# A change to a kernel

A Trainium2 kernel in raw Bass. Each change is traced through the code before it is run; then its result is given, and at the end why.

## The inputs

From the reference program:

~~~python
D_MODEL = 1024
BATCH = 1
SEQ = 256
DEPTH = 2
MIX_WIDTH = D_MODEL
GDN_HEADS = 4
GDN_HEAD_DIM = 128
GDN_WIDTH = GDN_HEADS * GDN_HEAD_DIM
GDN_CONV = 4
GDN_CHUNK = 64
NSA_HEADS = 8
NSA_KV_HEADS = 2
NSA_HEAD_DIM = 64
NSA_WIDTH = NSA_HEADS * NSA_HEAD_DIM
NSA_KV_WIDTH = NSA_KV_HEADS * NSA_HEAD_DIM
CMP_LEN = 32
CMP_STRIDE = 16
CMP_HIDDEN = 2 * NSA_HEAD_DIM
SEL_BLOCK = 64
N_SELECT = 16
WINDOW = 512
Q_BLOCK = 128
ROPE_THETA = 500000.0
ROT_DIM = NSA_HEAD_DIM // 4
D_FF = 2816
N_ADA = 9
NORM_EPS = 1e-6
IN_SIZES = (3 * GDN_WIDTH, GDN_WIDTH, GDN_HEADS, GDN_HEADS,
            NSA_WIDTH, NSA_KV_WIDTH, NSA_KV_WIDTH, NSA_KV_WIDTH,
            NSA_KV_WIDTH, NSA_KV_WIDTH, NSA_KV_WIDTH, 3 * NSA_HEADS)
IN_WIDTH = sum(IN_SIZES)
N_MIXERS = 2
N_META = 16
BLOCK = 128
EPS = 1e-6
NEG_INF = -1e30
FOX_HEADS = 16
FOX_HEAD_DIM = D_MODEL // FOX_HEADS
FOX_IN = 3 * D_MODEL + FOX_HEADS
FOX_FORGET_BIAS = 2.0
HG_HEADS = 8
HG_KEY_DIM = 128
N_GROUPS = 4
TOP_K = 2
def setup_inputs(seed=0):
    out = dict(first_inputs(seed))
    for name, value in second_inputs(seed + 1).items():
        if name != "x":
            out[name + "_2"] = value
    return out
def setup_inputs(seed=0):
    import zlib
    import numpy as np
    out = dict(_drawn_inputs(seed))
    spreads = {}
    factors = {'norm_g': 2.789,
     'gdn_norm_g': 5.031,
     'cmp_pe_k': 4.696,
     'nsa_norm_g': 4.081,
     'fox_norm_2': 3.613,
     'fox_b_f_2': 2.75,
     'fox_q_norm_2': 4.021,
     'fox_k_norm_2': 7.068,
     'hg_norm_2': 3.996,
     'hg_b_f_2': 64.0,
     'hg_lb_logits_2': 2.976,
     'hg_o_norm_2': 14.468,
     'moe_b_grp_2': 23.765,
     'moe_b_rt_2': 16.221,
     'moe_norm_2': 6.003}
    for name, (base, spread) in spreads.items():
        noise = np.random.default_rng([zlib.crc32(name.encode()), seed]).standard_normal(out[name].shape)
        drawn = base * np.exp(spread * noise) if base else spread * noise
        out[name] = jnp.asarray(drawn.astype(out[name].dtype))
    for name, factor in factors.items():
        out[name] = (out[name] * factor).astype(out[name].dtype)
    return out
~~~

## The kernel

This version passes the check below. Parts that the changes do not touch are left out, as marked.

~~~python
from contextlib import ExitStack
import numpy as np
import concourse.bass as bass
from concourse import mybir
P = 128
D = 1024
KC = D // P
T1 = 256
META = 16
T2 = T1 + META
DEPTH = 2
NADA = 9 * D // P
# ... lines 13 to 15 left out
NE = 32
# ... lines 17 to 19 left out
FOXH, FOXD = 16, 64
HGH = 8
NCMP = 15
ROT = 16
LEVELS = 7
RING = 8
COLS = 256
SLAB = KC * COLS
NEG = -1e30
KT2 = ((0, META), (META, P), (META + P, P))
# ... lines 30 to 32 left out
HI_RING = 6
# ... lines 34 to 38 left out
def layout(items):
    at, out = 0, {}
    for name, width in items:
        out[name] = (at, width)
# ... lines 43 to 49 stand in the diff
                    ("kg", 1), ("hg_g", KC), ("hg_bf", KC), ("hg_lb", 2 * KC), ("hg_og", 1),
                    ("moe_g", 2 * KC), ("a_log", DEPTH * GH), ("dt", DEPTH * GH), ("moe_b", DEPTH * 36),
                    ("fox_bf_row", FOXH), ("w2k", DEPTH * 64), ("w2v", DEPTH * 64), ("pek", DEPTH * 16),
                    ("pev", DEPTH * 16), ("wf", KC * FOXH), ("wr", DEPTH * KC * 36)])
# ... lines 54 to 60 left out
    for at, layer, first in (((0, 0), 0, ADA_PART), ((0, 1), 1, 0), ((1, 0), 1, ADA_PART)):
# ... lines 62 to 71 left out
    for st in stages:
# ... lines 73 to 97 left out
                out += [("edown", st[1], e, h, "pe") for h in range(2)]
    return out
def nth_slab(st, slab, n):
# ... lines 101 to 106 stand in the diff
    for s in plan:
        if s[0] == "gate":
            out.append(("up_done", count["up_done"] + 2))
            continue
        if s[0] == "up":
            name, n = "up_done", 2
        elif s[0] == "eup":
            name, n = "xu", s[3]
            if n == 0:
                out.append((name, count[name] + 1))
# ... lines 117 to 122 stand in the diff
            name, n = ("ada_rows" if s[3] == "pe" else "ada_acc"), 1
            count["ada_acc"] += s[3] == "pe"
        else:
            name, n = "proj_done", slab_jobs(s)
        count[name] += n
# ... lines 128 to 132 left out
def stage_jobs(st):
    out = []
    if st[0] == "mix":
        out += [("qkv", c, c // 2, c % 2 * P, "act") for c in range(12)]
        out += [("z", c, 6 + c // 2, c % 2 * P, "act") for c in range(4)]
        out += [("nq", c, 8 + c // 2, c % 2 * P, "act") for c in range(4)]
        out += [("nk", 0, 10, 0, "act"), ("vc", 0, 10, P, "act")]
        for i, slab in ((1, 11), (2, 12)):
            out += [("nk", i, slab, 0, "act")] + [("vtok", (i - 1, t), slab, P, "dve") for t in range(2)]
        out += [("gba", t, 13, 0, "dve") for t in range(2)]
        out += [("cmp", c, 14 + c, 0, "act") for c in range(2)]
        out += [("out", c, 16 + c // 2, c % 2 * P, "dve") for c in range(KC)]
    elif st[0] == "fox":
        out += [("fq", c, c // 2, c % 2 * P, "dve") for c in range(2 * KC)]
        out += [("fv", (i, t), 8 + i, 0, "act") for i in range(4) for t in range(3)]
# ... lines 148 to 155 stand in the diff
    jobs, read, n = [], [], {"act": 0, "dve": 0}
    for st in stages:
        for j in stage_jobs(st):
            n[j[4]] += 1
            jobs.append(j)
# ... lines 161 to 166 left out
    for st in stages:
# ... lines 168 to 173 left out
        elif st[0] in ("mix", "fox", "hg"):
# ... lines 175 to 185 left out
def slab_array(s, a):
    k = s[0]
    part = lambda w, i, at=0: rows(w[:, at + i * COLS:at + (i + 1) * COLS], KC)
# ... lines 189 to 211 left out
    if k == "eup":
        w = a["moe_w_up_2"][s[1], s[2]][s[4] * 512:(s[4] + 1) * 512]
        return rows(np.concatenate([w[:, s[3] * STEP:(s[3] + 1) * STEP], w[:, 512 + s[3] * STEP:512 + (s[3] + 1) * STEP]],
                                   axis=1), 4)
# ... lines 216 to 239 left out
    return np.ascontiguousarray(np.concatenate([parts[n] for n in VEC], axis=1))
def const_pack():
# ... lines 242 to 245 left out
    rope = np.zeros((P, P))
    for p in range(P):
        if p % 64 < 8:
            rope[p + 8, p] = -1.0
        elif p % 64 < 16:
            rope[p - 8, p] = 1.0
    out["rope"] = rope
# ... lines 253 to 259 stand in the diff
    out["invf"] = np.where(d < ROT, inv, 0.0)[:, None]
    out["eps"] = np.full((P, 1), 1e-6)
    out["rev"] = np.broadcast_to(PER_GROUP - np.arange(PER_GROUP)[None], (P, PER_GROUP))
    out["sel"] = (r % 32 == 0)[:, None]
    out["iota"] = np.broadcast_to(np.arange(SLOTS)[None], (P, SLOTS))
    out["slot_id"] = r[:, None] % W + W * np.arange(NE)[None]
    return np.ascontiguousarray(np.concatenate([np.asarray(out[n], np.float32) for n in CONST], axis=1))
# ... lines 267 to 278 left out
class Marks:
# ... lines 280 to 286 left out
    def value(self, engine, key):
        return self.noted[engine][key] if self.noted else 1
def build(nc, ap, stages, marks):
    plan = slab_plan(stages)
    free = releases(plan)
    with ExitStack() as ctx:
        sb = lambda name, shape, dt=F32: ctx.enter_context(nc.sbuf_tensor(name, shape, dt))
# ... lines 294 to 303 left out
        sil = sb("sil", [P, 2, T2])
# ... lines 305 to 313 left out
        ps = ctx.enter_context(nc.psum_tensor("ps", [P, 8, 512], F32))
        col = lambda name, i=0, n=1: vec[:, VEC[name][0] + i:VEC[name][0] + i + n]
        cst = lambda name, i=0, n=P: const[:, CONST[name][0] + i:CONST[name][0] + i + n]
        ident, ones, upper = cst("ident"), cst("ones"), cst("upper")
        eps = cst("eps", 0, 1)
        def view(at, *shape, whole=arena):
            n = int(np.prod(shape))
            v = whole[:, at:at + n]
            if len(shape) == 1:
                return v
            names = "abcd"[:len(shape)]
            return v.rearrange(f"p ({' '.join(names)}) -> p {' '.join(names)}", **dict(zip(names, shape)))
# ... lines 326 to 346 left out
        def _(sp):
# ... lines 348 to 352 left out
            def load(i):
                if i >= RING:
                    name, value = free[i - RING]
                    sp.wait_ge(s[name], value)
# ... lines 357 to 360 left out
            name, value = x_written(stages)[-1]
            sp.wait_ge(s[name], value)
            sp.dma_start(ap["outT"].rearrange("p (k n) -> p k n", k=KC), x[:, :, META:T2]).then_inc(s["out_done"], 16)
            sp.wait_ge(s["out_done"], 16)
        def stepper(engine, l=None, path="sparse"):
            eng = {"pe": nc.tensor, "act": nc.scalar, "dve": nc.vector}[engine]
            name = (lambda e: e + "_step") if l is None else (lambda e: f"{path}_{e}{l}")
            def mark(ins, *key):
                marks.put(name(engine), key)
                ins.then_inc(s[name(engine)], 1)
            def await_(other, *key):
                eng.wait_ge(s[name(other)], marks.value(name(other), key))
            return mark, await_
        jobs, job_read = job_table(stages)
        written = x_written(stages)
        bank = lambda i, n=512: ps[:, i, 0:n]
# ... lines 377 to 380 left out
        VB, KBE, KD, DECT, LL, QE, TT, OT, NW, STATE, VN = (11300, 12324, 13348, 14372, 15396, 16420, 17444, 18468,
                                                           19492, 20004, 20516)
        ATT = DECT
        FQ, FK, FV, LF, CQ, NCUM = 0, 2176, 4352, 7424, 7568, 7616
        PB, PT, RTMP, STAT = (11300, 12388, 13924, 14500)
        OACC = 14600
# ... lines 387 to 397 left out
        before = lambda q, e: sum(j[4] == e for j in jobs[:job_at[q]])
        act_before = lambda q: before(q, "act")
# ... lines 400 to 405 left out
        def attn_operands(st, br, i, j):
# ... lines 407 to 412 left out
            if br == 0:
                vv = [[(0, NCMP, view(VCMP, 2, 64)[0:NCMP, e])] for e in range(2)]
                return nqk[:, j], view(KCMP, NCMP), vv, KT1, NCMP
            vals = view(VT, 2, 2, P)
            vv = [[(k0, kn, vals[0:kn, br - 1, t, 64 * e:64 * e + 64]) for t, (k0, kn) in enumerate(KT1[:i + 1])]
                  for e in range(2)]
            return nqk[:, j], nqk[:, 4 + br], vv, KT1, sum(KT1[i])
# ... lines 420 to 425 stand in the diff
                                                                        15520, 16032, 17056, 17600)
        HTLO = 18144
        LG, SEL, GOH, GCAND, GEXP, EL, ECAND, EL2, TOP1, TOP2 = (RT, RT + 108, RT + 236, RT + 248, RT + 260, RT + 272,
                                                                RT + 296, RT + 368, RT + 320, RT + 344)
        GMAX, GIDX, EMAX1, EIDX1, EMAX2, EIDX2, GSUM, PAIR, GDEN = (RT + 204 + 3 * i for i in range(9))
        POSQ, SLOT, SLQ, GATE = GBC, RT + 392, RT + 398, RT + 404
# ... lines 432 to 441 left out
        part = lambda at, *shape: view(at, *shape, whole=arena_parts)
# ... lines 443 to 477 left out
        def _(pe):
            trip = [None]
            def w(name, value, per_trip):
                pe.wait_ge(s[name], value if trip[0] is None else trip[0] * per_trip + value)
# ... lines 482 to 484 left out
            mark, await_ = stepper("pe")
            def run_jobs(q, st, lo, hi, slab, job, rhs=h, h_at=None, behind=False):
                n = T1 if st[0] == "mix" else T2
# ... lines 488 to 494 stand in the diff
                                pe.wait_ge(s["ada_col"], shares_before(q))
# ... lines 496 to 503 stand in the diff
                        pe_col = "pev" if idx else "pek"
                        for i2 in range(16):
                            nc.tensor.matmul(ps[:, b, 0:2 * NCMP], wt[:, i2, :], kc2[:, idx, :, 2 * i2:2 * i2 + 225:16],
                                             start=(i2 == 0), stop=(i2 == 15))
                        for i2 in range(16):
                            mm = nc.tensor.matmul(ps[:, b, 64:65], wt[:, i2, :], col(pe_col, st[1] * 16 + i2),
                                                  start=(i2 == 0), stop=(i2 == 15))
                    elif kind in ("vtok", "gba", "fv", "hv"):
                        t = idx if kind == "gba" else idx[1]
                        at, size = (KT1 if st[0] == "mix" else KT2)[t]
                        width = {"vtok": P, "gba": 32}.get(kind, COLS)
                        if kind == "gba":
                            wt = ring[:, nth_slab(st, slab, sl) % RING, 0:KC * 32].rearrange("p (k n) -> p k n", k=KC)
                        for k in range(KC):
                            mm = nc.tensor.matmul(ps[0:size, b, 0:width], rhs[:, k, at:at + size],
                                                  wt[:, k, c0:c0 + width], start=(k == 0), stop=(k == KC - 1))
                    else:
                        for k in range(KC):
                            if h_at and i == 0:
                                pe.wait_ge(s[h_at[0]], h_at[1] + k + 1)
                            mm = nc.tensor.matmul(bank(b, n), wt[:, k, c0:c0 + P], rhs[:, k, 0:n],
                                                  start=(k == 0), stop=(k == KC - 1))
                    mm.then_inc(s["proj_done"], 1)
                    if behind:
                        ss_behind(q + 1, idx)
            def gdn(q, l):
# ... lines 530 to 538 left out
                name, value = job_read[proj_end(q) - 1]
# ... lines 540 to 599 left out
                kbe, vb, kd = view(KBE, 8, P), view(VB, 8, P), view(KD, 8, P)
                nw, vn, st1, att, qe = view(NW, 4, P), hid_v, view(STATE, 4, P), view(ATT, 8, P), view(QE, 8, P)
                for t in range(2):
                    await_("dve", q, "u", LEVELS - 1, t)
# ... lines 604 to 638 left out
                    mm = nc.tensor.matmul(ps[:, 4 + j // 2, j % 2 * T1:j % 2 * T1 + T1], cst("rope"), nqk[:, j],
                                          start=True, stop=True)
                    if j % 2 or j == 6:
                        mark(mm, q, "rot", j // 2)
            def nsa_compressed(q, l):
                hc = view(HC, 2, 2 * NCMP)
                pe.wait_ge(s["proj_act"], act_before(q) + 26)
# ... lines 646 to 704 left out
            def turn_outputs(q, st):
# ... lines 706 to 708 left out
                for i, (at, qn) in enumerate(tiles):
                    for j in range(0, chunks, 4):
# ... lines 711 to 713 left out
                        for c in range(4):
                            src = view(OACC, len(tiles), chunks * P)[0:qn, i, (j + c) * P:(j + c + 1) * P]
# ... lines 716 to 727 left out
            def fox_forget(q):
# ... lines 729 to 735 left out
                lf = view(LF, 3, FOXH)
                await_("dve", q, "lf", 2)
                for t, (at, size) in enumerate(KT2):
                    for u in range(t + 1):
                        un = KT2[u][1]
                        m = (upper if u == t else ones)[0:un, 0:size]
                        mm = nc.tensor.matmul(ps[0:size, 4 + t, 0:FOXH], m, lf[0:un, u], start=(u == 0), stop=(u == t))
                    mark(mm, q, "cq", t)
                for t, (at, size) in enumerate(KT2):
                    for u in range(t + 1):
                        un = KT2[u][1]
# ... lines 747 to 776 stand in the diff
                            await_("dve", q, "hst", t - 1)
# ... lines 778 to 784 stand in the diff
                        await_("dve", q, "hst", t - 1)
                        await_("act", q, "ho", t - 1)
                    for i in range(HGH):
                        o = ps[:, 6 + i // 4, i % 4 * P:i % 4 * P + n]
                        mm = nc.tensor.matmul(o, hv[0:n, t, i * P:(i + 1) * P], sc[0:n, i, 0:n], start=True,
# ... lines 790 to 793 left out
                    if t < 2:
                        await_("act", q, "hkdt", t)
# ... lines 796 to 841 left out
            def slot_rows(q):
                await_("dve", q, "gates")
                for t, (at, size) in enumerate(KT2):
                    for v, c in enumerate((SLQ, SLQ + 1, GATE, GATE + 1)):
                        value = view(c + 2 * t, 1)[0:size].to_broadcast([size, P])
# ... lines 847 to 918 left out
            def route(q, l, h_at):
                wr = col("wr", l * KC * 36, KC * 36).rearrange("p (k n) -> p k n", k=KC)
                for k in range(KC):
                    pe.wait_ge(s["h_mul"], h_at + k + 1)
# ... lines 923 to 1049 left out
            def up_split(t, i, n, first=False, h_at=None):
                for f in range(2):
# ... lines 1052 to 1054 left out
                    for j in range(2):
# ... lines 1056 to 1059 left out
                        for k in range(KC):
                            if h_at is not None and f == 0 and j == 0:
                                pe.wait_ge(s["h_lo"], h_at + k + 1)
# ... lines 1063 to 1080 left out
            for q, st in enumerate(stages):
# ... lines 1082 to 1116 left out
                elif st[0] == "mix":
                    job = job_at[q]
                    run_jobs(q, st, 0, 30, slab, job, h_at=("h_ready", n_ready - KC))
                    pe.wait_ge(s["proj_act"], act_before(q) + 24)
# ... lines 1121 to 1138 left out
                elif st[0] == "fox":
# ... lines 1140 to 1143 left out
                    pe.wait_ge(s["proj_act"], act_before(q) + 12)
# ... lines 1145 to 1148 left out
                    turn_outputs(q, st)
                    await_("act", q, "y_att", 5)
                    run_jobs(q, st, 28, 36, slab, job, behind=True)
# ... lines 1152 to 1160 stand in the diff
                elif st[0] == "moe":
                    moe_pe(q, st[1], slab, n_mul - KC)
                    slab += 6 * NE
        @block.scalar
        def _(act):
            chain = [0]
            trip = [None]
            def w(name, value, per_trip):
                act.wait_ge(s[name], value if trip[0] is None else trip[0] * per_trip + value)
# ... lines 1170 to 1173 left out
            def split_hi(i):
                m = split_at[i]
                slab_here(act, i)
                if m >= HI_RING:
                    name, value = free[split_slabs[m - HI_RING]]
                    act.wait_ge(s[name], value)
                nc.scalar.copy(hi_slab(i), slab_view(i)).then_inc(s["w_hi"], 1)
            mark, await_ = stepper("act")
            def take(j):
                act.wait_ge(s["proj_done"], j + 1)
# ... lines 1184 to 1253 left out
            def nsa_blocks(q, l, job):
                kc2, nqk = view(KC2, 2, 2, T1), view(NQK, 7, T1)
                await_("dve", q, "roped", 2)
                act.wait_ge(s["proj_act"], act_before(q) + 22)
# ... lines 1258 to 1262 left out
            def attention(q, st):
# ... lines 1264 to 1266 left out
                scale = 0.125 if st[0] == "mix" else 1.0
# ... lines 1268 to 1277 left out
                def copy(n):
                    br, i, j = units[n]
                    _, _, vv, tiles, keys = attn_operands(st, br, i, j)
                    qn = tiles[i][1]
                    await_("pe", q, "turn", n)
                    if n >= 2:
                        await_("pe", q, "pv", n - 2)
                    for e in range(2):
                        c = 0
                        if vv[e][0][1] < P:
                            kn = vv[e][0][1]
                            ins = nc.scalar.copy(pt[0:kn, n % 2, e, 0:qn], ps[0:kn, 4 + e, 0:qn])
                            c = 1
                        if c < len(vv[e]):
                            m = len(vv[e])
                            ins = nc.scalar.copy(pt[:, n % 2, e, c * P:m * P], ps[:, 4 + e, c * P:m * P])
                    mark(ins, q, "pt", n)
# ... lines 1295 to 1305 left out
            def take_outputs(q, st):
# ... lines 1307 to 1309 left out
                for i, (at, qn) in enumerate(tiles):
                    for j in range(0, chunks, 4):
                        await_("pe", q, "y_att", n)
                        first = (4 if st[0] == "mix" else 0) + j
                        src = ps[:, n % 4, :].rearrange("p (a n) -> p a n", a=4)[:, :, 0:qn]
# ... lines 1315 to 1337 left out
            def value_in(q, job, i):
                idx = stage_jobs(("fox",))[i][1]
                act.wait_ge(s["proj_done"], job + i + 1)
                size = KT2[idx[1]][1]
                nc.scalar.copy(view(FV, 3, D)[0:size, idx[1], idx[0] * COLS:(idx[0] + 1) * COLS],
                               ps[0:size, (job + i) % 4, 0:COLS]).then_inc(s["proj_act"], 1)
            def fox_forget(q):
# ... lines 1345 to 1352 left out
                mark(nc.scalar.activation(view(NCUM, T2)[0:FOXH], ps[0:FOXH, 7, 0:T2], ACT.Copy, scale=-1.0), q, "ncum")
            def hg_act(q, job, st):
                hq, hk, hb, hgt = view(HQ, KC, T2), view(HK, KC, T2), view(HB, KC, T2), view(HG, KC, T2)
# ... lines 1356 to 1371 stand in the diff
                        ins = nc.scalar.activation(hk[:, idx - KC], src, ACT.Sigmoid, bias=col("hg_bf", idx - KC))
# ... lines 1373 to 1399 stand in the diff
                            await_("pe", q, "hst", t - 1)
                        for b in range(2):
# ... lines 1402 to 1412 stand in the diff
                for c in range(KC):
                    await_("pe", q, "hon", c)
                    mark(nc.scalar.activation(sq[:, c], bank(c % 4, T2), ACT.Ln, scale=1.0 / P, bias=eps), q, "hon0", c)
# ... lines 1416 to 1468 left out
            def dense_act(q, l):
                steps = 2 * NE
                mark2, await2 = stepper("act", l, "dense")
                def gates(e):
                    w(f"gb_ps{l}", e + 1, 4)
                    nc.scalar.copy(view(GBC, 2, T2)[:, e % 2], bank(6, T2)).then_inc(s[f"gb_ready{l}"], 1)
                def step(k):
# ... lines 1476 to 1479 left out
                    for f in range(2):
# ... lines 1481 to 1487 left out
                        nc.scalar.activation(sil[:, f, 0:T2], bank(f, T2), ACT.Silu).then_inc(s[f"d_silu{l}"], 1)
# ... lines 1489 to 1508 left out
            def norm_root(q, n_norm, n):
                name, value = written[q]
                nc.scalar.preload_act_table_set("natural_log_exp_and_others")
                for i in range(4):
                    act.wait_ge(s[name], value if name in ("moe_x", "x_in") else value - 6 + 2 * i)
# ... lines 1514 to 1517 left out
                nc.scalar.activation(rstd[:, 0:n], rstd[:, 0:n], ACT.Exp, scale=-0.5).then_inc(s["rstd_ready"], 1)
            def shifted(st, n_h, n, shift):
                for k in range(KC):
                    act.wait_ge(s["h_mul"], n_h + k + 1)
# ... lines 1522 to 1527 left out
            def silu(u, par, n):
                act.wait_ge(s["up_done"], u + 1)
                nc.scalar.activation(sil[:, par, 0:n], ps[:, u % 3, 0:n], ACT.Silu).then_inc(s["silu_done"], 1)
            act.wait_ge(s["consts"], 32)
            nc.scalar.activation(cond[:], col("c", 0, KC), ACT.Silu).then_inc(s["cond_ready"], 1)
# ... lines 1533 to 1536 left out
            for q, st in enumerate(stages):
                slab = slab_at[q]
                if st[0] == "ada":
                    norm_root(q + 1, 0, norm_of(stages[q + 1])[0])
                    for a in range(ADA_PART):
# ... lines 1542 to 1544 left out
                        nc.scalar.copy(acc[:, a % 4, :], ps[:, 4 + a % 2, 0:COLS]).then_inc(s["ada_acc"], 1)
                    continue
                n, scale, shift = norm_of(st)
# ... lines 1548 to 1572 left out
                elif st[0] == "mix":
                    job = job_at[q]
                    qi, zs, nqk = view(QI, 12, T1 + 3), view(ZS, 4, T1), view(NQK, 7, T1)
                    for i, (kind, idx, _, _, eng) in enumerate(stage_jobs(st)[:30]):
                        if eng != "act":
                            continue
                        act.wait_ge(s["proj_done"], job + i + 1)
                        src = bank((job + i) % 4, T1)
# ... lines 1581 to 1586 left out
                        ins.then_inc(s["proj_act"], 1)
# ... lines 1588 to 1590 left out
                    for c in range(2):
                        act.wait_ge(s["proj_done"], job + 31 + c)
# ... lines 1593 to 1595 left out
                        nc.scalar.activation(hc[:, c], ps[:, b, 0:2 * NCMP], ACT.Silu, bias=cb[:, c:c + 1])\
                            .then_inc(s["proj_act"], 1)
# ... lines 1598 to 1617 left out
        def _(dve):
# ... lines 1619 to 1631 left out
            def conv(q, l):
# ... lines 1633 to 1635 left out
                for g in range(3):
                    for tap in range(4):
                        for c in range(4 * g, 4 * g + 4):
                            tapw = col("conv", (4 * l + tap) * 12 + c)
                            src = qi[:, c, tap:tap + T1]
# ... lines 1641 to 1792 left out
            def nsa_rope(q, l):
                nqk, tmp = view(NQK, 7, T1), view(RTMP, 2, T1)
# ... lines 1795 to 1806 left out
            def attention(q, st):
                units = attn_units(st)
                pb, stat = view(PB, 2, 2, T2), view(STAT, 2, 3, 2)
                scale = 0.125 if st[0] == "mix" else 1.0
# ... lines 1811 to 1850 left out
                def output(n):
# ... lines 1852 to 1866 left out
                    for e in range(2):
                        o = oacc[0:qn, i, j * P + 64 * e:j * P + 64 * e + 64]
                        src = ps[0:qn, 6 + n % 2, 64 * e:64 * e + 64]
# ... lines 1870 to 1895 left out
            def fox_qk(q, job):
                for c in range(2 * KC):
                    dve.wait_ge(s["proj_done"], job + c + 1)
                    nc.vector.tensor_copy(fox_chunk(c), bank((job + c) % 4, T2)).then_inc(s["proj_dve"], 1)
# ... lines 1900 to 1906 left out
            def fox_forget(q):
                lf, a, b = view(LF, 3, FOXH), view(LF + 48, 3, FOXH), view(LF + 96, 3, FOXH)
# ... lines 1909 to 1922 left out
            def hg_dve(q, job):
                hq, hk, hb, hgt = view(HQ, KC, T2), view(HK, KC, T2), view(HB, KC, T2), view(HG, KC, T2)
# ... lines 1925 to 1937 left out
                for c in range(KC):
                    dve.wait_ge(s["proj_act"], act_before(q) + KC + c + 1)
                    mark(nc.vector.tensor_scalar(hb[:, c], hk[:, c], lbs[:, 3, c:c + 1], lbs[:, 2, c:c + 1],
                                                 ALU.mult, ALU.add), q, "hf", c)
                for c in range(KC):
                    await_("dve", q, "hf", c)
                    mark(nc.vector.tensor_scalar(hk[:, c], hb[:, c], -1.0, 1.0, ALU.mult, ALU.add), q, "hk", c)
                for t, (at, n) in enumerate(KT2):
                    for c in range(KC):
                        await_("act", q, "lf", c)
# ... lines 1948 to 1989 stand in the diff
                        for half in range(2):
# ... lines 1991 to 2003 stand in the diff
                            src = ps[:, 4 + i // 4, i % 4 * P:(i % 4 + 1) * P]
                            if t == 0:
                                ins = nc.vector.tensor_copy(stt[:, i], src)
# ... lines 2007 to 2012 left out
                ho = view(HO, KC, T2)
# ... lines 2014 to 2035 left out
            def sort_tokens(q, l):
# ... lines 2037 to 2044 left out
                await_("pe", q, "count")
# ... lines 2046 to 2069 left out
                pair, gate = view(PAIR, 3), view(GATE, 3, 2)
# ... lines 2071 to 2082 left out
            def sparse_dve(q, l):
                mark2, await2 = stepper("dve", l)
                sile, hte, hide = view(SILE, 2, 2 * P), view(HTE, 2, 2 * P), view(HIDE, 2, 2 * P)
                ge, tmp, rows4 = view(GE, 2, T2), view(GTMP, 2, T2), view(ROWS, 4, T2)
# ... lines 2087 to 2129 left out
            def first_of(q, name, values, top, cand, index, onehot, n):
                wide = lambda v: v.rearrange("p (t a) -> p t a", a=1).to_broadcast([P, 3, n])
# ... lines 2132 to 2138 left out
                mark(nc.vector.tensor_reduce(index, cand, X_AXIS, ALU.max), q, name + "idx")
                await_("dve", q, name + "idx")
# ... lines 2141 to 2175 left out
            def dense_dve(q, l):
# ... lines 2177 to 2211 left out
                gate, oh = view(GATE, 3, 2), view(OH, 3, 2, NE)
# ... lines 2213 to 2409 left out
~~~

## The check

Each version is built for the chip and then run in the instruction-level simulator with its race detector on. The run must end, and the outputs must be finite and agree with the reference within bounds. A version can fail by a data race, a semaphore race, a deadlock, NaN or inf, wrong values, a read of memory that it has not written, or a refusal by the build. The simulator fills memory that was never written with NaN and refuses most reads of bytes that still belong to an earlier tile.

## Change 1, to the kernel above

~~~diff
--- before.py
+++ after.py
@@ -43,7 +43,7 @@
         at += width
     return out, at
 CONST, NCONST = layout([("ident", P), ("ones", P), ("upper", P), ("negrow", T2), ("strict", P), ("blk64", P),
-                        ("rope", P), ("lev", LEVELS * P), ("levT", LEVELS * P), ("cneg", 2 * NCMP),
+                        ("rope", P), ("lev", LEVELS * P), ("near", 6 * 32), ("cneg", 2 * NCMP),
                         ("invf", 1), ("eps", 1), ("iota", SLOTS), ("slot_id", NE), ("sel", 1), ("rev", PER_GROUP)])
 VEC, NVEC = layout([("c", KC), ("ada_b", DEPTH * NADA), ("norm_g", DEPTH * 3 * KC), ("final_g", KC),
                     ("conv", DEPTH * 4 * 12), ("gdn_g", DEPTH), ("nsa_g", DEPTH), ("fox_g", KC), ("qg", 1),
@@ -101,6 +101,7 @@
     return slab + n + (min(n, ADA_PART) if st[0] == "mix" else 0)
 def slab_width(s):
     return KC * 32 if s[0] == "mixin" and s[2] == 13 else SLAB
+HG_LAST = tuple(range(2, 18, 2)) + (29, 30, 31, 32, 26, 28, 34, 36)
 def releases(plan):
     count = dict(up_done=0, y_done=0, ada_rows=0, ada_acc=0, proj_done=0, xu=0, xd=0)
     out = []
@@ -117,6 +118,10 @@
                 continue
         elif s[0] == "edown":
             name, n = "xd", 1
+        elif s[0] == "hgin":
+            out.append(("proj_done", count["proj_done"] + HG_LAST[s[1]]))
+            count["proj_done"] += HG_LAST[-1] if s[1] == 15 else 0
+            continue
         elif s[0] == "down":
             name, n = "y_done", KC
         elif s[0] == "ada":
@@ -148,8 +153,9 @@
         out += [("out", c, 12 + c // 2, c % 2 * P, "dve") for c in range(KC)]
     elif st[0] == "hg":
         out += [("hq", c, c // 2, c % 2 * P, "act") for c in range(2 * KC)]
-        out += [("hv", (i, t), 8 + i, 0, "act") for i in range(4) for t in range(3)]
-        out += [("hgate", c, 12 + c // 2, c % 2 * P, "act") for c in range(KC)]
+        value = lambda t: [("hv", (i, t), 8 + i, 0, "act") for i in range(4)]
+        gate = lambda c0: [("hgate", c, 12 + c // 2, c % 2 * P, "act") for c in range(c0, c0 + 4)]
+        out += value(0) + value(1) + gate(0) + value(2) + gate(4)
         out += [("out", c, 16 + c // 2, c % 2 * P, "dve") for c in range(KC)]
     return out
 def job_table(stages):
@@ -253,7 +259,8 @@
     lev = [((q // (2 * s) == k // (2 * s)) & (q % (2 * s) >= s) & (k % (2 * s) < s)).astype(float)
            for s in (2 ** i for i in range(LEVELS))]
     out["lev"] = np.concatenate(lev, axis=1)
-    out["levT"] = np.concatenate([m.T for m in lev], axis=1)
+    near = lambda m: m[q, q // 32 * 32 + np.arange(32)[None]]
+    out["near"] = np.concatenate([near(np.eye(P))] + [near(m.T) for m in lev[:5]], axis=1)
     out["cneg"] = np.concatenate([np.where(16 * np.arange(NCMP)[None] + 31 <= t0 + q, 0.0, NEG) for t0, _ in KT1], axis=1)
     d = r % 64
     inv = np.power(np.float32(500000.0), -(d % 8).astype(np.float32) * np.float32(2.0 / ROT))
@@ -420,6 +427,9 @@
         HQ, HB, HK, HG, HV = 0, 2176, 4352, 6528, 8704
         HSC, HE, HTMP, HQE, HKD, HKDT, HST, HO, HLB, HEB = (11776, 12800, 13824, 14848, 15872, 16896, 17920, 18944,
                                                              21120, 21160)
+        HE2, HNEAR = HTMP, 21168
+        hg_jobs = ((16, 20), (20, 28), (28, 36))
+        hg_tmp = sil.rearrange("p a n -> p (a n)")[:, 0:8 * 32].rearrange("p (h n) -> p h n", h=8)
         RT, GT, GTT, GSEL, GBC = 0, 480, 576, 848, 1392
         MM, OH, POS, PRD, STARTS, CNT, INTS = 1936, 2032, 2224, 2320, 2512, 2544, 2580
         XE, PM, PRQ, ROWS, HTOK, XS, SILE, HTE, HIDE, YSB, GE, GTMP = (2620, 3644, 5276, 5470, 6560, 9632, 14496, 15008,
@@ -488,7 +498,8 @@
                 seen = None
                 for i, (kind, idx, sl, c0, _) in list(enumerate(stage_jobs(st)))[lo:hi]:
                     j = job + i
-                    b = j % 4
+                    turns = 2 if kind in ("hv", "hgate") else 4
+                    b = j % turns
                     if sl != seen:
                         if st[0] == "mix" and 3 <= sl < 14:
                             if sl == 3:
@@ -496,8 +507,8 @@
                             ada_cols(ada_before(q) + sl - 3, sl - 3)
                         slab_here(pe, nth_slab(st, slab, sl))
                         seen = sl
-                    if j >= 4:
-                        pe.wait_ge(s[job_read[j - 4][0]], job_read[j - 4][1])
+                    if j >= turns:
+                        pe.wait_ge(s[job_read[j - turns][0]], job_read[j - turns][1])
                     wt = slab_view(nth_slab(st, slab, sl))
                     if kind == "cmp":
                         wt, kc2 = slab_view(nth_slab(st, slab, sl), 16), view(KC2, 2, 2, T1)
@@ -747,30 +758,45 @@
                         m = (upper if u == t else ones)[0:un, 0:size]
                         mm = nc.tensor.matmul(ps[0:FOXH, 7, at:at + size], lf[0:un, u], m, start=(u == 0), stop=(u == t))
                 mark(mm, q, "ck")
-            def hg_scan(q):
-                e8, sc, kd, kdt, stt = view(HE, 8, P), view(HSC, 8, P), view(HKD, 8, P), view(HKDT, 8, P), view(HST, 8, P)
+            def hg_scan(q, st, slab, job):
+                sc, kd, kdt, stt = view(HSC, 8, P), view(HKD, 8, P), view(HKDT, 8, P), view(HST, 8, P)
                 qeb, hv = view(HQE, 8, P), view(HV, 3, D)
                 hq, hk = view(HQ, KC, T2), view(HK, KC, T2)
                 for t, (at, n) in enumerate(KT2):
                     levels = n.bit_length() - 1
+                    wide = min(n, 32)
+                    todo, end = hg_jobs[t]
                     for lev in range(-1, levels):
-                        b = 2 * (lev % 2)
+                        b = 2 + (lev + 1) % 2
                         if lev >= 0:
                             await_("dve", q, "eq", t, lev)
                         else:
                             await_("dve", q, "hk", KC - 1)
                         if t and lev < 1:
-                            await_("dve", q, "hsum", t - 1)
+                            await_("act", q, "hsum", t - 1)
                         if lev >= 1:
                             await_("dve", q, "hmask", t, lev - 2)
+                        ev = view(HE2 if lev % 2 else HE, 8, P)
                         for i in range(HGH):
                             if lev < 0:
                                 lhs, rhs = hk[:, i, at:at + n], hq[:, i, at:at + n]
                             else:
-                                lhs = rhs = e8[:, i, 0:n]
-                            mm = nc.tensor.matmul(ps[0:n, b + i // 4, i % 4 * P:i % 4 * P + n], lhs, rhs,
-                                                  start=True, stop=True)
+                                lhs = rhs = ev[:, i]
+                            if lev == 6:
+                                mm = nc.tensor.matmul(ps[0:64, b, 64 * i:64 * i + 64], lhs[:, 0:64], rhs[:, 64:128],
+                                                      start=True, stop=True)
+                            elif lev == 5:
+                                for c in (0, 64):
+                                    mm = nc.tensor.matmul(ps[c:c + 32, b, 32 * i:32 * i + 32], lhs[:, c:c + 32],
+                                                          rhs[:, c + 32:c + 64], start=True, stop=True)
+                            else:
+                                for c in range(0, n, wide):
+                                    mm = nc.tensor.matmul(ps[c:c + wide, b, 32 * i:32 * i + wide], lhs[:, c:c + wide],
+                                                          rhs[:, c:c + wide], start=True, stop=True)
                         mark(mm, q, "hs", t, lev)
+                        if todo < end:
+                            run_jobs(q, st, todo, todo + 1, slab, job)
+                            todo += 1
                     if t < 2:
                         await_("dve", q, "hkd", t)
                         if t:
@@ -778,7 +804,8 @@
                         for i in range(HGH):
                             mm = nc.tensor.transpose(ps[0:n, 4 + i // 4, i % 4 * P:(i % 4 + 1) * P], kd[:, i, 0:n], ident)
                         mark(mm, q, "hkdt", t)
-                    await_("dve", q, "hsum", t)
+                    await_("act", q, "hsum", t)
+                    pe.wait_ge(s["proj_act"], act_before(q) + (20, 24, 32)[t])
                     await_("act", q, "hqe", t)
                     await_("dve", q, "hqe", t)
                     if t:
@@ -1152,9 +1179,8 @@
                     slab += 16
                 elif st[0] == "hg":
                     job = job_at[q]
-                    run_jobs(q, st, 0, 36, slab, job, h_at=("h_mul", n_mul - KC))
-                    pe.wait_ge(s["proj_act"], act_before(q) + 36)
-                    hg_scan(q)
+                    run_jobs(q, st, 0, 16, slab, job, h_at=("h_mul", n_mul - KC))
+                    hg_scan(q, st, slab, job)
                     await_("dve", q, "y_hg")
                     run_jobs(q, st, 36, 44, slab, job, behind=True)
                     slab += 20
@@ -1356,16 +1382,10 @@
                 lbs = view(HLB, 4, KC)
                 await_("dve", q, "lb0")
                 mark(nc.scalar.activation(lbs[:, 0:2], lbs[:, 0:2], ACT.Exp), q, "lb")
-                order = [i for i, j in enumerate(stage_jobs(st)) if j[4] == "act"]
-                for i in order:
+                def take(i):
                     kind, idx, _, _, _ = stage_jobs(st)[i]
-                    if kind == "hgate" and idx == 0:
-                        nc.scalar.preload_act_table_set("natural_log_exp_and_others")
-                        for c in range(KC):
-                            await_("dve", q, "hk", c)
-                            mark(nc.scalar.activation(hb[:, c], hb[:, c], ACT.Ln), q, "lf", c)
                     act.wait_ge(s["proj_done"], job + i + 1)
-                    src = bank((job + i) % 4, T2)
+                    src = bank((job + i) % (4 if kind == "hq" else 2), T2)
                     if kind == "hq" and idx < KC:
                         ins = nc.scalar.activation(hq[:, idx], src, ACT.Silu)
                     elif kind == "hq":
@@ -1373,27 +1393,52 @@
                     elif kind == "hv":
                         size = KT2[idx[1]][1]
                         ins = nc.scalar.copy(view(HV, 3, D)[0:size, idx[1], idx[0] * COLS:(idx[0] + 1) * COLS],
-                                             ps[0:size, (job + i) % 4, 0:COLS])
+                                             ps[0:size, (job + i) % 2, 0:COLS])
                     else:
-                        ins = nc.scalar.activation(hgt[:, idx], src, ACT.Silu)
+                        ins = nc.scalar.copy(hgt[:, idx], src)
                     ins.then_inc(s["proj_act"], 1)
+                for i in range(16):
+                    take(i)
                 nc.scalar.preload_act_table_set("natural_log_exp_and_others")
-                e8, kd, qeb, kdt, ho = view(HE, 8, P), view(HKD, 8, P), view(HQE, 8, P), view(HKDT, 8, P), view(HO, KC, T2)
+                for c in range(KC):
+                    await_("dve", q, "hk", c)
+                    mark(nc.scalar.activation(hb[:, c], hb[:, c], ACT.Ln), q, "lf", c)
+                kd, qeb, kdt, ho = view(HKD, 8, P), view(HQE, 8, P), view(HKDT, 8, P), view(HO, KC, T2)
+                sc, near = view(HSC, 8, P), view(HNEAR, 8, 32)
                 for t, (at, n) in enumerate(KT2):
+                    levels = n.bit_length() - 1
+                    def decay(lev):
+                        await_("dve", q, "dif", t, lev)
+                        sz = 1 << lev
+                        v = view(HE2 if lev % 2 else HE, 8, P)[:, :, 0:n].rearrange("p h (m a b) -> p h m a b", a=2, b=sz)
+                        nc.scalar.activation(v[:, :, :, 0], v[:, :, :, 0], ACT.Exp, scale=-1.0)
+                        mark(nc.scalar.activation(v[:, :, :, 1], v[:, :, :, 1], ACT.Exp), q, "ee", t, lev)
                     await_("dve", q, "cum", t)
                     if t:
                         await_("pe", q, "ho", t - 1)
+                    decay(0)
+                    decay(1)
                     mark(nc.scalar.activation(qeb[:, :, 0:n], hb[:, :, at:at + n], ACT.Exp), q, "hqe", t)
                     await_("dve", q, "kdd", t)
                     mark(nc.scalar.activation(kd[:, :, 0:n], kd[:, :, 0:n], ACT.Exp), q, "kdd", t)
                     if t == 1:
                         mark(nc.scalar.activation(view(HEB, 8), hb[:, :, at + n - 1], ACT.Exp), q, "heb")
-                    for lev in range(n.bit_length() - 1):
-                        await_("dve", q, "dif", t, lev)
-                        sz = 1 << lev
-                        v = e8[:, :, 0:n].rearrange("p h (m a b) -> p h m a b", a=2, b=sz)
-                        nc.scalar.activation(v[:, :, :, 0], v[:, :, :, 0], ACT.Exp, scale=-1.0)
-                        mark(nc.scalar.activation(v[:, :, :, 1], v[:, :, :, 1], ACT.Exp), q, "ee", t, lev)
+                    for k, i in enumerate(range(*hg_jobs[t])):
+                        take(i)
+                        if k + 2 < levels:
+                            decay(k + 2)
+                    if t:
+                        await_("pe", q, "hs", t, 5)
+                        for c in (0, 64):
+                            nc.scalar.copy(sc[c:c + 32, :, c + 32:c + 64],
+                                           ps[c:c + 32, 2, 0:256].rearrange("p (h n) -> p h n", h=8))
+                        await_("pe", q, "hs", t, 6)
+                        nc.scalar.copy(sc[0:64, :, 64:128], ps[0:64, 3, :].rearrange("p (h n) -> p h n", h=8))
+                    wide = min(n, 32)
+                    await_("dve", q, "hacc", t, min(levels, 5) - 1)
+                    for c in range(0, n, wide):
+                        ins = nc.scalar.copy(sc[c:c + wide, :, c:c + wide], near[c:c + wide, :, 0:wide])
+                    mark(ins, q, "hsum", t)
                     if t < 2:
                         await_("pe", q, "hkdt", t)
                         if t:
@@ -1402,11 +1447,15 @@
                             ins = nc.scalar.copy(kdt[0:n, 4 * b:4 * b + 4],
                                                  ps[0:n, 4 + b, :].rearrange("p (a n) -> p a n", a=4))
                         mark(ins, q, "hkdt", t)
+                    else:
+                        act.wait_ge(s["proj_act"], act_before(q) + 36)
+                        mark(nc.scalar.activation(hgt, hgt, ACT.Silu), q, "hgate")
                     await_("pe", q, "ho", t)
                     for b in range(2):
                         ins = nc.scalar.copy(ho[:, 4 * b:4 * b + 4, at:at + n],
                                              ps[:, 6 + b, :].rearrange("p (a n) -> p a n", a=4)[:, :, 0:n])
                     mark(ins, q, "ho", t)
+                nc.scalar.preload_act_table_set("natural_log_exp_and_others")
                 await_("act", q, "ho", 2)
                 for b in range(2):
                     mark(nc.scalar.activation(sq[:, 4 * b:4 * b + 4], ho[:, 4 * b:4 * b + 4], ACT.Square), q, "hosq", b)
@@ -1948,42 +1997,33 @@
                         ins = nc.vector.tensor_tensor_scan(hb[:, c, at:at + n], ones[:, 0:n], hb[:, c, at:at + n], 0.0,
                                                            ALU.mult, ALU.add)
                     mark(ins, q, "cum", t)
-                e8, sc, kd, tmp = view(HE, 8, P), view(HSC, 8, P), view(HKD, 8, P), view(HTMP, 8, P)
+                kd, near = view(HKD, 8, P), view(HNEAR, 8, 32)
+                mark(nc.vector.memset(view(HSC, 8, P), 0.0), q, "hzero")
                 qeb, stt = view(HQE, 8, P), view(HST, 8, P)
                 def masked(t, n, lev):
+                    wide = min(n, 32)
                     await_("pe", q, "hs", t, lev)
-                    m = (ident if lev < 0 else cst("levT", lev * P))[0:n, 0:n]
-                    m = m.rearrange("p (a n) -> p a n", a=1).to_broadcast([n, 8, n])
-                    b = 2 * (lev % 2)
-                    src = ps[0:n, b:b + 2, :].rearrange("p b (a n) -> p (b a) n", a=4)[:, :, 0:n]
+                    m = cst("near", 32 * (lev + 1), wide)[0:n].rearrange("p (a n) -> p a n", a=1).to_broadcast([n, 8, wide])
+                    src = ps[0:n, 2 + (lev + 1) % 2, 0:256].rearrange("p (a n) -> p a n", a=8)[:, :, 0:wide]
                     if lev < 0:
                         if t:
-                            await_("pe", q, "ho", t - 1)
-                        mark(nc.vector.tensor_tensor(sc[0:n, :, 0:n], src, m, ALU.mult), q, "hmask", t, lev)
+                            await_("act", q, "hsum", t - 1)
+                        mark(nc.vector.tensor_tensor(near[0:n, :, 0:wide], src, m, ALU.mult), q, "hmask", t, lev)
                         return
-                    mark(nc.vector.tensor_tensor(tmp[0:n, :, 0:n], src, m, ALU.mult), q, "hmask", t, lev)
+                    mark(nc.vector.tensor_tensor(hg_tmp[0:n, :, 0:wide], src, m, ALU.mult), q, "hmask", t, lev)
                     await_("dve", q, "hmask", t, lev)
-                    mark(nc.vector.tensor_tensor(sc[0:n, :, 0:n], sc[0:n, :, 0:n], tmp[0:n, :, 0:n], ALU.add),
-                         q, *(("hsum", t) if lev == n.bit_length() - 2 else ("hacc", t, lev)))
+                    mark(nc.vector.tensor_tensor(near[0:n, :, 0:wide], near[0:n, :, 0:wide], hg_tmp[0:n, :, 0:wide], ALU.add),
+                         q, "hacc", t, lev)
                 for t, (at, n) in enumerate(KT2):
                     levels = n.bit_length() - 1
                     await_("dve", q, "cum", t)
-                    end = hb[:, :, at + n - 1:at + n].to_broadcast([P, 8, n])
-                    if t:
-                        await_("pe", q, "hkdt", t - 1)
-                    mark(nc.vector.tensor_tensor(kd[:, :, 0:n], end, hb[:, :, at:at + n], ALU.subtract), q, "kdd", t)
-                    await_("act", q, "hqe", t)
-                    mark(nc.vector.tensor_tensor(qeb[:, :, 0:n], qeb[:, :, 0:n], hq[:, :, at:at + n], ALU.mult),
-                         q, "hqe", t)
-                    await_("act", q, "kdd", t)
-                    mark(nc.vector.tensor_tensor(kd[:, :, 0:n], kd[:, :, 0:n], hk[:, :, at:at + n], ALU.mult),
-                         q, "hkd", t)
-                    for lev in range(levels):
+                    split = lambda v, sz: v.rearrange("p h (m a b) -> p h m a b", a=2, b=sz)
+                    every = lambda lev: view(HE2 if lev % 2 else HE, 8, P)[:, :, 0:n]
+                    def differences(lev):
                         sz = 1 << lev
-                        split = lambda v: v.rearrange("p h (m a b) -> p h m a b", a=2, b=sz)
-                        ev, bv = split(e8[:, :, 0:n]), split(hb[:, :, at:at + n])
-                        if lev:
-                            await_("pe", q, "hs", t, lev - 1)
+                        ev, bv = split(every(lev), sz), split(hb[:, :, at:at + n], sz)
+                        if lev >= 2:
+                            await_("pe", q, "hs", t, lev - 2)
                         elif t:
                             await_("pe", q, "hs", t - 1, KT2[t - 1][1].bit_length() - 2)
                         m = n // (2 * sz)
@@ -1991,13 +2031,36 @@
                             ref = bv[:, :, :, 0, sz - 1:sz].to_broadcast([P, 8, m, sz])
                             ins = nc.vector.tensor_tensor(ev[:, :, :, half], bv[:, :, :, half], ref, ALU.subtract)
                         mark(ins, q, "dif", t, lev)
-                        masked(t, n, lev - 1)
+                    def weighted(lev):
+                        ev = split(every(lev), 1 << lev)
+                        qv, kv = split(hq[:, :, at:at + n], 1 << lev), split(hk[:, :, at:at + n], 1 << lev)
                         await_("act", q, "ee", t, lev)
-                        qv, kv = split(hq[:, :, at:at + n]), split(hk[:, :, at:at + n])
                         nc.vector.tensor_tensor(ev[:, :, :, 0], ev[:, :, :, 0], kv[:, :, :, 0], ALU.mult)
                         mark(nc.vector.tensor_tensor(ev[:, :, :, 1], ev[:, :, :, 1], qv[:, :, :, 1], ALU.mult),
                              q, "eq", t, lev)
-                    masked(t, n, levels - 1)
+                    differences(0)
+                    differences(1)
+                    end = hb[:, :, at + n - 1:at + n].to_broadcast([P, 8, n])
+                    if t:
+                        await_("pe", q, "hkdt", t - 1)
+                    mark(nc.vector.tensor_tensor(kd[:, :, 0:n], end, hb[:, :, at:at + n], ALU.subtract), q, "kdd", t)
+                    weighted(0)
+                    weighted(1)
+                    for lev in range(levels):
+                        if lev < 6:
+                            masked(t, n, lev - 1)
+                        if lev + 2 < levels:
+                            differences(lev + 2)
+                            weighted(lev + 2)
+                        if lev == 1:
+                            await_("act", q, "hqe", t)
+                            mark(nc.vector.tensor_tensor(qeb[:, :, 0:n], qeb[:, :, 0:n], hq[:, :, at:at + n], ALU.mult),
+                                 q, "hqe", t)
+                            await_("act", q, "kdd", t)
+                            mark(nc.vector.tensor_tensor(kd[:, :, 0:n], kd[:, :, 0:n], hk[:, :, at:at + n], ALU.mult),
+                                 q, "hkd", t)
+                    if levels < 6:
+                        masked(t, n, levels - 1)
                     if t < 2:
                         await_("pe", q, "hst", t)
                         for i in range(HGH):
~~~

### Trace

1. Hunks in order:
 - `CONST`: `levT` goes; `near`, 6*32 columns, comes.
 - `HG_LAST` and `releases`: ring release values on `proj_done` for `hgin` slabs.
 - `stage_jobs`: the order of hg jobs 16..35.
 - `const_pack`: the data of `near`.
 - Layout: `HE2` on `HTMP`, `HNEAR` at 21168, `hg_jobs`, `hg_tmp` inside `sil`.
 - `run_jobs`: banks 0 and 1 for `hv`/`hgate`.
 - PE `hg_scan`: scores in banks 2 and 3 in narrow blocks, jobs interleaved, new waits; its caller runs only jobs 0..15 first.
 - Act: local `take`, `decay`, copies into `sc`, late Silu, table preload.
 - DVE: zeroed `HSC`, masks into `near`, two decay buffers.

2. Release counts. Jobs 16-19 are `hv` t=0, 20-23 t=1, 24-27 gate 0-3, 28-31 t=2, 32-35 gate 4-7. Slabs 0-7 end after 2,4,..,16 jobs. Slab 8 is last read by job 28, count 29; slabs 9-11 give 30, 31, 32. Slab 12 ends with job 25, count 26; slab 13 gives 28; slabs 14 and 15 give 34 and 36. The tuple agrees. Could the ring starve? Slabs 8..15 are exactly eight and need only slabs 0..7 released. Slab 16 waits for 29, and its first use is job 36. That closes.

3. Projection banks. Job 16 waits for the read of job 14, job 17 for that of 15. These lie in banks 2/3 or 0/1 depending on `job % 4`. Either way all readers are act with one count, so 14 read implies 12 and 13 read. Job 18 waits for 16, and so on. Job 36 returns to four turns and waits for the read of job 32, although job 34 used its bank parity. Is that a race? PE first awaits `y_hg`, the product of the final act steps. Act executed `act.wait_ge(s["proj_act"], act_before(q) + 36)` before `ho` 2, so job 35 was read. The same chain protects `h` from being overwritten under job 35.

4. Score banks. Level -1 is bank 2, 0 bank 3, 1 bank 2, ..., 5 bank 2, 6 bank 3. First trip: `await_("dve", q, "hk", KC - 1)` rests on DVE's `proj_act` wait KC+7+1 = 16, so banks 2/3 are free of `hq`. Level 3 waits for `hmask` 1, level 5 for `hmask` 3, level 6 for `hmask` 4. The next t at levels -1 and 0 awaits act's `hsum` t-1, marked after the copies of levels 5 and 6 and after `hacc`. At t=0 levels=4, and `hacc` 3 follows both masks. No bank has two engines at once.

5. Matmul legality. Outputs start at partitions 0, 32, 64, 96, legal column tiles in the Trainium skill's tensor engine page. Each is start and stop, so cleared bits in a bank × quadrant harm no sum. Level 6 writes 8*64 = 512 fp32, exactly a bank. Level 5 writes rows 0-31 and 64-95, columns 0-255; act reads exactly those.

6. Coverage of `sc`. At n=128, diagonal 32-blocks come from `near`, blocks (0,1) and (2,3) from level 5, rows 0-63 × columns 64-127 from level 6. That is the whole upper triangle; the lower stays at the memset's 0. t=0 touches only 16×16, overwritten at t=1. Is the memset ordered before act? Act awaits later DVE marks (`dif`, `hacc`). Act's rewrite for t follows `await_("pe", q, "ho", t - 1)`. `near` masks: row k, column k//32*32+j of `m.T` for levels 0..4, and eye at index 0; `32 * (lev + 1)` selects them properly. Levels 5 and 6 need no mask, since key half and query half are sliced apart.

7. Accumulation in `near`. Add at level L waits for `hmask` L, which counts past `hacc` L-1, so the same-engine read is covered. Level -1 of the next t awaits act's `hsum`. `hg_tmp` is 256 of the 544 columns of `sil`; its writer and reader here are DVE alone, and other stages' `sil` uses are separated by the stage chain.

8. Decay buffers. `differences(2)` rewrites HE after `hs` 0, `differences(3)` HE2 after `hs` 1. At a new t both wait for the last level of t-1. Act's exponentials await `dif`, DVE's products await `ee`, PE awaits `eq`. No unordered pair appears.

9. Deadlock, t=0. DVE gives dif 0, dif 1, kdd. Act does decay 0 and 1, hqe, kdd, then `take(16)`. PE has issued hs -1 and job 16, so act proceeds to decay 2. DVE masks -1, needs hs 0 for dif 2, then ee 2, available after take 16. PE's job 18 after hs 1 needs only read 16. Five levels serve four jobs.
 Middle, t=1: job 20+k follows hs k-1; act takes it, then decays k+2; DVE iteration k needs hs k, and PE needs hmask k-2, already done in iteration k-1. At lev 6 PE needs `hmask` 4 from DVE iteration 5. Eight levels serve jobs 20..27.
 Last, t=2: jobs 28..35, again eight. The waits 20, 24, 32 match the `hv` reads of each t. Then `hqe` and `hkd` come in iteration 1; `hkdt` (only for t < 2) and `hsum` follow. No cycle.

10. Late gate. Act copies raw gates into `hgt`, waits on 36 of its own increments, and applies Silu in place. DVE's readers after `ho` 2 or `hon` see a later act count than `hgate`. The table is switched back by the preload after the loop. Queries `qeb`, keys `kd` keep their waits on `ho` t-1 and `hkdt` t-1.

11. Space. `HNEAR` ends at 21168+256 = 21424; the arena's width is in omitted lines, so its bound cannot be formed. Replacing `levT` by `near` frees 704 constant columns. Other users of `levT`, `tmp` or `e8` would also be in omitted lines; no printed line uses them.

12. Weighing: the riskiest new access is the `hv`/`hgate` write to banks 0 and 1 beside the scan, closed by `job_read[j - turns]` and, at the return to four banks, by `y_hg`. No printed fault remains; the forecast is that the check is passed, with the unseen arena width as the residual risk.

Verdict before the run: it passes the check (chance of passing: 83 in 100).

### Result

The version failed with a data race.

~~~text
RaceCondition: Single-core race (core 0)
WRITE(sil) without proper synchronization with prior op READ(sil) which is DVE instruction #2646, but this WRITE is only synchronized with DVE instructions through #2645.
Prior Instruction I-30861 : DVE TensorTensor wait:S[dve_step]>=900 out=[dt.float32@arena_set+21168:[[21640, 16], [32, 8], [1, 16]]] in=[dt.float32@arena_set+21168:[[21640, 16], [32, 8], [1, 16]], dt.float32@sil_set:[[544, 16], [32, 8], [1, 16]]] op=AluOpType.add  update:S[dve_step]++1
Current Instruction I-30863 : DVE TensorTensor wait:S[pe_step]>=407 out=[dt.float32@sil_set:[[544, 16], [32, 8], [1, 16]]] in=[dt.float32@ps_set+1536:[[4096, 16], [32, 8], [1, 16]], dt.float32@constants_set+2032:[[2745, 16], [0, 8], [1, 16]]] op=AluOpType.mult  update:S[dve_step]++1
~~~

## Trying a fix

The message names two DVE instructions on `sil`, where `hg_tmp` lies. The prior read is #2646, an add into `near` at arena 21168; the current write is a mask product. Its width 16 means t=0. `near` starts at constant column 1936, so 2032 is 32*3 further: level 2, in bank 3 (1536). The add is therefore level 1's. The product waits only for `hs` 2, and PE issued that after `eq` 2, marked in iteration 0, before this add. Iteration 2 has no `differences(4)`, since levels=4, so no `ee` wait covers the add either. The change's iteration order with `if lev + 2 < levels:` set this off, against step 7. Level 3's product repeats the gap. A wait for the previous `hacc` in `masked` serves every call; level 0 is already covered by act's `hsum` for t above 0.

~~~diff
--- before.py
+++ after.py
@@ -2011,4 +2011,6 @@
                         mark(nc.vector.tensor_tensor(near[0:n, :, 0:wide], src, m, ALU.mult), q, "hmask", t, lev)
                         return
+                    if lev >= 1:
+                        await_("dve", q, "hacc", t, lev - 1)
                     mark(nc.vector.tensor_tensor(hg_tmp[0:n, :, 0:wide], src, m, ALU.mult), q, "hmask", t, lev)
                     await_("dve", q, "hmask", t, lev)
~~~

Each product from level 1 on now waits until the add that read `hg_tmp` has finished. That add precedes it on DVE and depends on nothing later, so no cycle arises; no count or space changes. Levels 0 at t=1 and t=2 rest on `hsum`, which follows the last `hacc`. The remaining risk is a second fault hidden behind this one, in the later tiles, the interleaved jobs or lines left out. Chance of passing: 84 in 100.

The patched version passed the check.

The pass confirms that the wait on `hacc` of the level before orders every reuse of `hg_tmp` from level 1 on, and shows no second fault; the patched version was not run on a chip. It is a cure. Where an `ee` wait already lies between two masks the new wait orders nothing further.

## Why change 1 failed

The deciding rule comes from the checker: a DVE write over bytes that an earlier DVE instruction reads needs a wait that covers that read or an explicit drain. In the passing kernel `eq` of level L was marked after the add of level L-1, so the wait for `hs` L implied it. The Trainium skill's VectorE page calls the DRAIN no visibility fence and measures a stale same-engine read-after-write, not this write-after-read. Harm on a chip is unclear, though both instructions walk the same pattern in a FIFO queue.

The trace in hindsight. Step 7 went wrong at "its writer and reader here are DVE alone". It checked the add's read of `near` through `hmask` L, then took one engine as sufficient order for reusing `hg_tmp`, and sought no wait from the level L product back to the level L-1 add.

The printed lines separate the safe levels from the open ones. At t=0, the level 1 product is safe: `weighted(3)` awaits `ee` 3, which act marks after `dif` 3, itself marked after the level 0 add. Levels 2 and 3 have no such step between. At n=128 each product from level 1 to level 4 has one before it, so only the 16-row tile is exposed.

Step 11 left the arena bound open; the message's row of 21640 elements holds the 21424. Step 12 carried the error of step 7 on: "No printed fault remains" was false, since the gap stands in the printed lines of `masked`.

To carry over. When a software-pipelining change issues a producer earlier, recheck each single scratch buffer on the same engine for a wait that covers its previous read, and trace the shortest tile, where the interleaved steps drop out.
